# A change to a kernel

A Trainium2 kernel in raw Bass. Each change is traced through the code before it is run; then its result is given, and at the end why.

## The inputs

From the reference program:

~~~python
D_MODEL = 1024
BATCH = 1
SEQ = 512
DEPTH = 1
CHUNK = 64
Q_BLOCK = 128
DA_HEADS = 4
DA_HEAD_DIM = 64
DA_WIDTH = DA_HEADS * 2 * DA_HEAD_DIM
SB_HEADS = 8
SB_HEAD_DIM = 64
SB_WIDTH = SB_HEADS * SB_HEAD_DIM
MIX_WIDTH = DA_WIDTH + SB_WIDTH
IN_WIDTH = 3 * DA_WIDTH + 3 * SB_WIDTH
REL_BUCKETS = 32
REL_MAX_DIST = 128
N_GROUPS = 4
EXPERTS_PER_GROUP = 8
N_EXPERTS = N_GROUPS * EXPERTS_PER_GROUP
TOP_K = 2
EXPERT_HIDDEN = 512
MOE_BLOCK = 256
EPS = 1e-6
CTX_LEN = 256
GRID_W = 64
FOURIER_GROUPS = 4
FOURIER_GROUP_DIM = 128
FOURIER_WIDTH = FOURIER_GROUPS * FOURIER_GROUP_DIM
MLA_HEADS = 8
QK_NOPE_DIM = 64
QK_ROPE_DIM = 32
V_HEAD_DIM = 64
Q_LORA_RANK = 256
KV_LORA_RANK = 128
MIX_WIDTH_2 = FOURIER_WIDTH + MLA_HEADS * V_HEAD_DIM
KV_COL = FOURIER_WIDTH + Q_LORA_RANK
IN_WIDTH_2 = FOURIER_WIDTH + Q_LORA_RANK + KV_LORA_RANK + QK_ROPE_DIM
D_FF = -(-8 * D_MODEL // (3 * 256)) * 256
ROPE_BASE = 10000.0
NORM_EPS = 1e-6
_drawn_inputs = setup_inputs
def setup_inputs(seed=0):
    out = dict(first_inputs(seed))
    for name, value in second_inputs(seed + 1).items():
        if name != "x":
            out[name + "_2"] = value
    return out
def setup_inputs(seed=0):
    import zlib
    import numpy as np
    out = dict(_drawn_inputs(seed))
    spreads = {}
    factors = {'qn_g': 2.677,
     'kn_g': 3.153,
     'lam_q1': 62.068,
     'sb_out_g': 2.824,
     'b_router_g': 53.608,
     'b_router_e': 6.544,
     'ctx_2': 3.155,
     'g_q_a_2': 8.0,
     'g_kv_a_2': 2.978,
     'lam_k2': 2.77,
     'subln_g': 4.071,
     'g_ffn': 2.86,
     'b_ada_2': 3.83,
     'g_post_mix_2': 4.877,
     'g_pre_ffn_2': 3.261,
     'g_post_ffn_2': 4.54}
    for name, (base, spread) in spreads.items():
        noise = np.random.default_rng([zlib.crc32(name.encode()), seed]).standard_normal(out[name].shape)
        drawn = base * np.exp(spread * noise) if base else spread * noise
        out[name] = __import__('jax').numpy.asarray(drawn.astype(out[name].dtype))
    for name, factor in factors.items():
        out[name] = (out[name] * factor).astype(out[name].dtype)
    return out
~~~

## The kernel

This version passes the check below. Parts that the changes do not touch are left out, as marked.

~~~python
from contextlib import ExitStack
import numpy as np
import concourse.bass as bass
from concourse import mybir
F32 = mybir.dt.float32
F32R = mybir.dt.float32r
SBUF_BYTES = 229376
I32 = mybir.dt.int32
ALU = mybir.AluOpType
ACT = mybir.ActivationFunctionType
AX = mybir.AxisListType.X
EPS = 1e-6
NSLOT = 5
SLOT = 4096
CAP = 64
# ... lines 16 to 26 stand in the diff
    def __call__(self, ins):
        self.n += 1
        ins.then_inc(self.sem, 1)
        self.e.wait_ge(self.sem, self.n)
def bc(a, n):
    return a.unsqueeze(len(a.shape)).to_broadcast(list(a.shape) + [n])
# ... lines 33 to 36 left out
def mm(e, o, l, r, first, last):
    return e.matmul(o, l, r, start=first, stop=last, skip_group_check=True)
def acc(e, o, pairs):
    for k, (l, r) in enumerate(pairs):
        m = mm(e, o, l, r, k == 0, k == len(pairs) - 1)
    return m
# ... lines 43 to 50 left out
def body(nc, ctx, I, out):
    base, end = {}, [-(-(SBUF_BYTES - nc.sbuf_bytes_remaining) // 32) * 32]
    def sb(name, shape, dt=F32):
        base[name] = end[0]
        end[0] += -(-4 * int(np.prod(shape[1:])) // 32) * 32
        assert end[0] <= SBUF_BYTES
        return nc.alloc_sbuf_tensor_at(name, shape, dt, offset=base[name])
    def again(name, shape, on, at=0):
        return nc.alloc_sbuf_tensor_at(name, shape, F32R, offset=base[on] + 4 * at)
    def sem(name):
        return ctx.enter_context(nc.semaphore(name))
    ring = sb("ring", [128, NSLOT, SLOT])
    X = sb("X", [128, 4, 1024])
    B1 = sb("B1", [128, 4096])
    B23 = sb("B23", [128, 12288])
    B2, B3 = B23[:, 0:4096], B23[:, 4096:12288]
    TO = sb("TO", [128, 4096])
    TMP = sb("TMP", [128, 4096])
# ... lines 69 to 80 stand in the diff
    ones = CST[:, C_ONE:C_ONE + 128]
    ntri = CST[:, C_NTRI:C_NTRI + 128]
# ... lines 83 to 85 left out
    iota = CST[:, C_IOTA:C_IOTA + 128]
    iexp = CST[:, C_IE:C_IE + 32]
# ... lines 88 to 93 stand in the diff
        at[0] += n
        assert at[0] <= N_PARAM + 320
        return PRM[:, at[0] - n:at[0]]
    g_attn, g_ffn, g_pre, g_pref, g_post, g_postf = (prm(8) for _ in range(6))
    qg, kg, sbg, slg, kvg = (prm(1) for _ in range(5))
# ... lines 99 to 106 left out
    MOD = prm(96).rearrange("p (k r) -> p k r", r=2)
    Am = prm(16).rearrange("p (k r) -> p k r", r=2)
    Af = prm(8)
    GPm, GPf = prm(8), prm(8)
    ss, rs = prm(4), prm(4)
    sso, rso = prm(16), prm(16)
# ... lines 113 to 119 stand in the diff
    incl = prm(32)
    xn = B1[:, :].rearrange("p (t n) -> p t n", t=4)
    junk, JX = TMP[:, 0:1024], TMP[:, 1024:2048]
    OHB = TMP[0:32, 3072:3712]
    brs = B3[0:4, 6144:6784]
    HH, HL = (again(n, [128, 8, 512], o) for n, o in (("HH", "B23"), ("HL", "TO")))
# ... lines 126 to 132 stand in the diff
    NORM = [ring[:, 0, 1280:1792], LW[:, 0:512]]
# ... lines 134 to 164 left out
    OHX = B2[:, 1024:1536].rearrange("p (t n) -> p t n", t=4)
    XT = [B2[:, 1536 + 1024 * k:2560 + 1024 * k].rearrange("p (c n) -> p c n", c=8) for k in range(2)]
# ... lines 167 to 173 stand in the diff
    itf = small[:, 56:57]
    dat = [0]
    def tmp(*shape):
        n = int(np.prod(shape))
        w = TMP[:, dat[0]:dat[0] + n]
        dat[0] += n
        assert dat[0] <= 3584
        if len(shape) == 2:
            return w.rearrange("p (a b) -> p a b", a=shape[0])
        if len(shape) == 3:
            return w.rearrange("p (a b c) -> p a b c", a=shape[0], b=shape[1])
        return w
# ... lines 186 to 192 left out
    OX = [TMP[:, 256 * j:256 * j + 256].rearrange("p (t n) -> p t n", t=4) for j in range(2)]
# ... lines 194 to 204 stand in the diff
    FT = B3[:, 0:1281]
# ... lines 206 to 215 left out
    KB = [ring[0:96, 4, 768 * h:768 * h + 768] for h in range(5)] + [TO[0:96, 1024 + 768 * h:1792 + 768 * h] for h in range(3)]
    KR = KB[0][64:96, :]
    KVc = ring[:, 4, 3840:4096]
    kraw_c, kraw = TO[:, 3328:3584], TO[:, 3584:4096]
# ... lines 220 to 265 left out
    where, before, landed = [], [], []
# ... lines 267 to 284 left out
        before.append(max([j for j in range(i) if where[j] == k], default=None))
# ... lines 286 to 296 left out
    W1, W0 = slot(i1, 8, 416), slot(i0, 8, 512)
    WQ = slot(iw, 2, 768)
    WKV = slot_at(iw, 1536, 2560)
# ... lines 300 to 304 left out
    prm_in, cst_in, ohb_in, brow_out, tbr_in, zero_out = (
        sem(n) for n in ("prm_in", "cst_in", "ohb_in", "brow_out", "tbr_in", "zero_out"))
    x_sq, xs_act = sem("x_sq"), sem("xs_act")
    eps_set, zero_set, x_rstd, xn_act, xn_dve, qg_set, brow_mm, brow_cp = (
        sem(n) for n in ("eps_set", "zero_set", "x_rstd", "xn_act", "xn_dve", "qg_set", "brow_mm", "brow_cp"))
    xT_mm, hT_hi, hT_lo, proj_hi, proj_lo, proj_mm = (
        sem(n) for n in ("xT_mm", "hT_hi", "hT_lo", "proj_hi", "proj_lo", "proj_mm"))
    dn_act, dn_mm, dqk_out, dv_out, sq_out, sk_out, sv_out = (
        sem(n) for n in ("dn_act", "dn_mm", "dqk_out", "dv_out", "sq_out", "sk_out", "sv_out"))
    tb_set, lam_dot, lam_exp, lam_set, cs_exp, cs_set = (
        sem(n) for n in ("tb_set", "lam_dot", "lam_exp", "lam_set", "cs_exp", "cs_set"))
    da_r, da_q = sem("da_r"), sem("da_q")
    da_s, da_max, da_exp, da_w, da_T, da_wt, da_o, od_out = (
        sem(n) for n in ("da_s", "da_max", "da_exp", "da_w", "da_T", "da_wt", "da_o", "od_out"))
    ada_mm, ada_row, ada_T, ada_mod, mod_set = (sem(n) for n in ("ada_mm", "ada_row", "ada_T", "ada_mod", "mod_set"))
    tri_set, sb_z, sb_log, sb_relu, sb_lsel, sb_split, sb_s, sb_exp, sb_asel, sb_o, sb_oT = (
        sem(n) for n in ("tri_set", "sb_z", "sb_log", "sb_relu", "sb_lsel", "sb_split", "sb_s", "sb_exp", "sb_asel", "sb_o", "sb_oT"))
    sbn_act, sbn_mm, sbn_out, od_sq, od_rs, od_nrm, od_T, od_hi, od_lo, so_hi, so_lo = (
        sem(n) for n in ("sbn_act", "sbn_mm", "sbn_out", "od_sq", "od_rs", "od_nrm", "od_T", "od_hi", "od_lo", "so_hi", "so_lo"))
    wo_hi, wo_lo, wo_mm, x1 = (sem(n) for n in ("wo_hi", "wo_lo", "wo_mm", "x1"))
# ... lines 325 to 339 stand in the diff
                    ada_mm, ada_row, ada_T, ada_mod, tri_set, sb_z, sb_log, sb_relu, sb_lsel, sb_split, sb_s, sb_exp,
# ... lines 341 to 349 stand in the diff
        next(again_) for n in ("qr_mm", "q_dve", "q_act", "kr_mm", "kr_dve", "pos_mm", "pos_act", "pos_dve", "tu_mm", "tu_dve"))
    v_mm, v_act, k_mm, k_dve, k_act, kr_pool = (next(again_) for n in ("v_mm", "v_act", "k_mm", "k_dve", "k_act", "kr_pool"))
    dg_set, sp_mm, sp_cp, cw_mm, cw_cp, fi_mm, fi_cp, eo_set, fc_mm, fc_cp, ft_mm, ft_cp, fo_cp = (
        next(again_) for n in ("dg_set", "sp_mm", "sp_cp", "cw_mm", "cw_cp", "fi_mm", "fi_cp", "eo_set", "fc_mm", "fc_cp", "ft_mm", "ft_cp", "fo_cp"))
    ml_s, ml_max, ml_e, ml_n, ml_T, ml_pt, ml_o, ml_cat = (
        next(again_) for n in ("ml_s", "ml_max", "ml_e", "ml_n", "ml_T", "ml_pt", "ml_o", "ml_cat"))
    wout_mm, gm_act, gm_dve, x3_act, x3n = (next(again_) for n in ("wout_mm", "gm_act", "gm_dve", "x3_act", "x3n"))
    h3_T, h3_act, h3_dve, h3_hi, h3_lo = (next(again_) for n in ("h3_T", "h3_act", "h3_dve", "h3_hi", "h3_lo"))
    ws_hi, ws_lo, gu_mm, sg_act, at_dve, as_hi, as_lo, down_mm, gf_act, gf_dve = (
        next(again_) for n in ("ws_hi", "ws_lo", "gu_mm", "sg_act", "at_dve", "as_hi", "as_lo", "ffn_down_mm", "gf_act", "gf_dve"))
# ... lines 360 to 375 left out
    def passes(step):
        def go(e):
            n = e.alloc_register("passes")
            e.reg_load(n, SMI[0:1, 8:9])
            with e.If_ne(n, 0):
                with e.Fori(0, e.snap(n, min_val=1, max_val=NOVF)):
                    step(e)
        return go
    def sp_pass(e):
        for s in (go_dve, go_pe, go_act):
# ... lines 386 to 400 stand in the diff
            e.dma_start(slot_at(i, 0, items[i].shape[1]), items[i]).then_inc(slot_in[where[i]], 16)
        for t in range(4):
            e.dma_start(X[:, t, :], I["x"][0, 128 * t:128 * t + 128, :]).then_inc(x_in[t], 16)
# ... lines 404 to 427 left out
        load(I_EXP + 5)
# ... lines 429 to 434 stand in the diff
                e.dma_start(crows, I["ctx_2"][0].rearrange("(t p) n -> p t n", p=128)).then_inc(ctx_in, 16)
            e.wait_ge(*consumed(before[i]))
            load(i)
        e.wait_ge(up_mm, 12)
# ... lines 439 to 450 stand in the diff
        for i in range(I_OUT, len(items)):
            e.wait_ge(*consumed(before[i]))
            load(i)
        for k in range(4):
            for c, n in ((slice(0, 1024), 2),) if k < 3 else ((slice(0, 512), 2), (slice(512, 1024), 4)):
                e.wait_ge(gf_dve, 2 * k + n)
                e.dma_start(out[0, 128 * k:128 * k + 128, c], X[:, k, c]).then_inc(out_done, 16)
# ... lines 458 to 464 stand in the diff
            for g in (2, 1, 0):
# ... lines 466 to 469 left out
                if i >= 1:
                    e.wait_ge(sb_exp, 3 * (i - 1) + 3 - g)
# ... lines 472 to 483 stand in the diff
        for h in range(1, 8):
            e.tensor_copy(KB[h][64:96, :], KR).then_inc(kr_pool, 1)
    def pe_pass(e):
        e.wait_ge(go_pe, 1)
        e.sem_clear(go_pe)
# ... lines 489 to 494 stand in the diff
        e.wait_ge(ov_wb, 16)
# ... lines 496 to 502 left out
        m.then_inc(ov_pe, 1)
        e.wait_ge(ov_dve, 4)
        e.wait_ge(ov_w2, 16)
# ... lines 506 to 511 stand in the diff
        for k in range(4):
# ... lines 513 to 759 left out
        def gather(p):
            k = p % 2
            e.wait_ge(oh_set, 3 * p + 3)
            if p == 0:
                e.wait_ge(h2n, 4)
            for n in range(2):
                if p:
                    e.wait_ge(ga_xt, 2 * p - 1 + n)
                for q in range(4):
# ... lines 769 to 774 stand in the diff
            e.wait_ge(up_hg, x + 1)
            for f in range(4):
                t = e.transpose(P[4][:, 64 * f:64 * f + 64], HG[x % 2][:, 128 * f:128 * f + 128], ident[0:64, 0:64])
            t.then_inc(hg_T, 1)
        def ctx_cols(c):
            if c:
# ... lines 781 to 786 stand in the diff
            t.then_inc(cT_mm, 1)
        gather(0)
        for x in range(NE + 1):
            if x < NE:
                i = I_EXP + 3 * x
                w13, b = [slot_at(i + k, 0, 4096).rearrange("p (w c n) -> p w c n", w=2, c=4) for k in range(2)], 2 + x % 2
                if x % 2 == 0:
                    e.wait_ge(ga_xt, x + 2)
                if x >= 2:
# ... lines 796 to 801 stand in the diff
                        e.wait_ge(slot_in[where[i + 1]], landed[i + 1])
# ... lines 803 to 807 left out
# ... lines 808 to 823 stand in the diff
                    for h in range(2):
                        m = mm(e, P[b][64 * h:64 * h + 64, :], HT[y % 2][:, f, :], w2[:, f, 512 * h:512 * h + 512], f == 0, f == 3)
# ... lines 826 to 858 stand in the diff
                    e.wait_ge((hT_dve, hT_act)[c // 4], 13 + c % 4)
                t = mm(e, P[m], W1[:, c, 128 * m:128 * m + 128], hT[:, c, :], c == 0, c == 7)
# ... lines 861 to 1089 left out
                down(18 + q, k, (9 + q // 2) % 2, q % 2)
# ... lines 1091 to 1099 stand in the diff
            e.add_instruction(mybir.InstLoadActFuncSet(
                name=nc.get_next_instruction_name(), engine=e.engine, act_func_set_id=LN_EXP, ins=[], outs=[]))
        def ln(dst, src, n):
            return e.activation(dst, src, ACT.Ln, scale=1.0 / n, bias=epsc[0:src.shape[0], :])
        def rsqrt(dst):
            return e.activation(dst, dst, ACT.Exp, scale=-0.5)
# ... lines 1106 to 1132 left out
        for c in range(8):
            e.wait_ge(xT_mm, c + 1)
# ... lines 1135 to 1147 stand in the diff
                e.activation(sq[:, n - 1, :], P[n - 1], ACT.Copy, scale=0.125).then_inc(sq_out, 1)
# ... lines 1149 to 1291 left out
        e.wait_ge(si_set, 1)
        for x in range(NE + 1):
            if x == 24:
# ... lines 1295 to 1301 stand in the diff
                rsqrt(rso[:, 0:2]).then_inc(cr_act, 1)
            if x < NE:
                if x:
# ... lines 1305 to 1343 stand in the diff
            e.wait_ge(xo_act, 4 * k + 2)
# ... lines 1345 to 1353 stand in the diff
            e.activation(QSQ[m], P[m], ACT.Square).then_inc(qa_act, 1)
        e.wait_ge(qn_mm, 1)
        ln(qden, P[4], 256).then_inc(qa_act, 1)
# ... lines 1357 to 1516 left out
    def v_pass(e):
        e.wait_ge(go_dve, 1)
        e.sem_clear(go_dve)
        step = Steps(e, ov_step)
# ... lines 1521 to 1539 stand in the diff
            return e.tensor_tensor(dst, src, high, ALU.subtract)
        def times(dst, src, s, other, op1):
            return e.scalar_tensor_tensor(out=dst, in0=src, scalar=s, in1=other, op0=ALU.mult, op1=op1)
# ... lines 1543 to 1575 left out
        for n in range(16):
# ... lines 1577 to 1587 left out
            if n == 1:
# ... lines 1589 to 1594 left out
                step = Steps(e, cs_set)
# ... lines 1596 to 1600 left out
            if 5 <= n <= 8:
                if n == 5:
                    e.wait_ge(brow_out, 16)
                e.wait_ge(proj_mm, n)
# ... lines 1605 to 1611 stand in the diff
        e.wait_ge(qg_set, 1)
# ... lines 1613 to 1728 left out
        step = Steps(e, rt_step)
# ... lines 1730 to 1753 left out
        step(e.scalar_tensor_tensor(out=l8b, in0=oh1, scalar=NEG, in1=l8, op0=ALU.mult, op1=ALU.add))
# ... lines 1755 to 1758 left out
        ej, wk, rank, S0, cnt, cond = tmp(2, 4), tmp(2, 4, 32), tmp(2, 4), tmp(2, 4), tmp(32), tmp(2, 4)
# ... lines 1760 to 1770 left out
        def one_hot(p):
            k = p % 2
            if p >= 2:
                e.wait_ge(ga_mm, 2 * p - 2)
            if p:
                e.wait_ge(oh_set, 3 * p)
            for j, dst in ((0, OH[k]), (1, OHX)):
                e.scalar_tensor_tensor(out=dst, in0=bc((S if p else S0)[:, j, :], 128), scalar=-128.0 * p, in1=mid(iota, 4),
                                       op0=ALU.add, op1=ALU.is_equal).then_inc(oh_set, 1)
            e.wait_ge(oh_set, 3 * p + 2)
            e.tensor_tensor(OH[k], OH[k], OHX, ALU.add).then_inc(oh_set, 1)
# ... lines 1782 to 1797 left out
        step(e.tensor_scalar(dn_, e2, 1.0, None, ALU.add))
# ... lines 1799 to 1804 stand in the diff
            step(e.memset(z[:, 0:16], 0.0))
        tt(cmp, bc(cnt, 7), mid(thr, 32), ALU.is_gt)
        red(own, cmp, ALU.add)
        step(e.tensor_copy(nov[0][:, 16:48], own))
        for k, sh in enumerate((1, 2, 4, 8, 16)):
# ... lines 1810 to 1816 stand in the diff
        red(tj, cm, ALU.add)
# ... lines 1818 to 1821 left out
        tt(ov, ov, cond, ALU.mult)
# ... lines 1823 to 1831 stand in the diff
            e.wait_ge(up_sl, x + 1)
            e.tensor_tensor(HG[x % 2], P[2 + x % 2][0:64, :], SL, ALU.mult).then_inc(up_hg, 1)
        def hidden_cols(y):
            if y >= 2:
                e.wait_ge(dn_mm2, y - 1)
            e.wait_ge(hg_T, y + 1)
            e.tensor_copy(HT[y % 2], P[4][:, 0:256].rearrange("p (f n) -> p f n", f=4)).then_inc(ht_cp, 1)
        def ctx_cols(c):
            e.wait_ge(cT_mm, c // 2 + 1)
            for d in range(2):
                e.tensor_scalar(hcT[:, c + d, :], P[5][:, 256 * d:256 * d + 256], Am[:, c + d, 1:2], MOD[:, c + d, 1:2],
                                ALU.mult, ALU.add).then_inc(cT_dve, 1)
        for x in range(NE + 1):
            if x == 24:
# ... lines 1846 to 1892 stand in the diff
# ... lines 1893 to 2052 left out
def constants():
# ... lines 2054 to 2067 left out
    c[:, C_I99:C_I99 + 8] = np.arange(8)[None, :] - 99
# ... lines 2069 to 2074 stand in the diff
    n = np.abs(rel)
# ... lines 2076 to 2094 left out
    return {"CST": c, "OHB": ohb, "FT": ft, "ROPE": np.tile(rope, (4, 1))}
# ... lines 2096 to 2114 left out
        wr.reshape(8, 128, 64).transpose(1, 0, 2).reshape(128, 512), rb], axis=1))
# ... lines 2116 to 2143 left out
    arrays, I = {}, {}
# ... lines 2145 to 2151 left out
        I[n] = nc.dram_tensor(f"in_{n}", a.shape, mybir.dt.from_np(a.dtype), kind="ExternalInput").ap()
# ... lines 2153 to 2156 left out
~~~

## The check

Each version is built for the chip and then run in the instruction-level simulator with its race detector on. The run must end, and the outputs must be finite and agree with the reference within bounds. A version can fail by a data race, a semaphore race, a deadlock, NaN or inf, wrong values, a read of memory that it has not written, or a refusal by the build. The simulator fills memory that was never written with NaN and refuses most reads of bytes that still belong to an earlier tile.

## Change 1, to the kernel above

~~~diff
--- before.py
+++ after.py
@@ -16,11 +16,13 @@
 NE = 32
 NOVF = 15
 NTILE = NE + NOVF
+NCOL = NTILE + 1
+NOBODY = 99999.0
 NEG = -1e30
 LN_EXP = 6
 N_PARAM = 927
-C_ID, C_BLK, C_ONE, C_NTRI, C_NONE, C_STRI, C_REV, C_IOTA, C_IE, C_THR, C_PERM, C_I99, C_THH, C_FOLD, C_END = (
-    0, 128, 256, 384, 512, 640, 768, 896, 1024, 1056, 1064, 1192, 1200, 1208, 1272)
+C_ID, C_BLK, C_ONE, C_NTRI, C_NONE, C_STRI, C_REV, C_IOTA, C_IE, C_THR, C_PERM, C_I99, C_THH, C_FOLD, C_TOK, C_END = (
+    0, 128, 256, 384, 512, 640, 768, 896, 1024, 1056, 1064, 1192, 1200, 1208, 1272, 1276)
 class Steps:
     def __init__(self, e, sem):
         self.e, self.sem, self.n = e, sem, 0
@@ -69,12 +71,13 @@
     CST = sb("CST", [128, C_END])
     PRM = sb("PRM", [128, N_PARAM + 320])
     LW = sb("LW", [128, 512])
-    SMI = sb("SMI", [128, 12], I32)
+    SMI = sb("SMI", [128, 28], I32)
     MISC = sb("MISC", [128, 448])
     ps = ctx.enter_context(nc.psum_tensor("ps", [128, 8, 512], F32))
     psf = ps[:, :, :].rearrange("p b n -> p (b n)")
     P = [ps[:, b, :] for b in range(8)]
-    ydram = nc.dram_tensor("yslots", (NTILE * CAP, 1024), F32, kind="Internal").ap()
+    tdram = nc.dram_tensor("table", (CAP * NCOL, 2), F32, kind="Internal").ap()
+    xndram = nc.dram_tensor("xnormed", (512, 1024), F32, kind="Internal").ap()
     bdram = nc.dram_tensor("biasrow", (4, 640), F32, kind="Internal").ap()
     ident = CST[:, C_ID:C_ID + 128]
     blk = CST[:, C_BLK:C_BLK + 128]
@@ -88,6 +91,7 @@
     thr, thh = CST[:, C_THR:C_THR + 7], CST[:, C_THH:C_THH + 7]
     i99 = CST[:, C_I99:C_I99 + 8]
     perm = CST[:, C_PERM:C_PERM + 128]
+    tok = CST[:, C_TOK:C_TOK + 4]
     fold, fold_t = (CST[:, C_FOLD + 32 * k:C_FOLD + 32 * k + 32] for k in range(2))
     at = [0]
     def prm(n):
@@ -113,7 +117,6 @@
     nlam = prm(1)
     lt = prm(4)
     mx, nm, zz, rz = (prm(6) for _ in range(4))
-    gate = prm(8).rearrange("p (j t) -> p j t", j=2)
     S = prm(8).rearrange("p (j t) -> p j t", j=2)
     small = prm(64)
     epsc = prm(1)
@@ -126,7 +129,7 @@
     dq, dk, sq, sk = (B3[:, 2048 * m:2048 * m + 2048].rearrange("p (m n) -> p m n", m=4) for m in range(4))
     dv = B1[:, 0:2048].rearrange("p (t n) -> p t n", t=4)
     sv = B1[:, 2048:4096].rearrange("p (t n) -> p t n", t=4)
-    ZERO = B1[0:64, 0:1024]
+    INIT = B1[0:64, 0:2 * NCOL].rearrange("p (n w) -> p n w", w=2)
     ADA_AT = {1: 0, 4: 1, 6: 2, 9: 3, 11: 4, 13: 5}
     SK_BANKS, DV_BANKS = (4, 5, 6, 3), (4, 5, 6, 3)
     UH, UL = ([again(f"{n}{k}", [128, 1024], "ring", SLOT * 3 + 2048 * k + a) for k in range(2)] for n, a in (("UH", 0), ("UL", 1024)))
@@ -167,7 +170,14 @@
     SL = TMP[0:64, 0:512]
     HG = [TMP[0:64, 512 + 512 * k:1024 + 512 * k] for k in range(2)]
     HT = [TMP[:, 1536 + 256 * k:1792 + 256 * k].rearrange("p (f n) -> p f n", f=4) for k in range(2)]
-    YS = [TMP[:, 2048 + 512 * k:2560 + 512 * k] for k in range(2)]
+    YH, YL = again("YH", [128, 512], "TMP", 2048), again("YL", [128, 512], "TMP", 2560)
+    XG = [TMP[:, 3072:4096], B2[:, 0:1024]]
+    OHT = [again(f"OHT{k}", [128, 512], "B23", 1024 + 2560 * k) for k in range(2)]
+    TAB = MISC[:, 0:2 * NCOL].rearrange("p (n w) -> p n w", w=2)
+    SRC = MISC[:, 96:112].rearrange("p (t j w) -> p t j w", t=4, j=2)
+    gate = SRC[:, :, :, 1].rearrange("p t j -> p j t")
+    IDX = SMI[:, 12:28]
+    place_of = LW[:, 0:512]
     hcT = TO[:, 0:2048].rearrange("p (c n) -> p c n", c=8)
     crows = TO[:, 2048:4096].rearrange("p (t n) -> p t n", t=2)
     SI = SMI[:, 0:8].rearrange("p (j t) -> p j t", j=2)
@@ -194,11 +204,11 @@
     XX = TMP[:, 512:1024].rearrange("p (c n) -> p c n", c=8)
     SX, HX, YX = TMP[0:64, 1024:1536], TMP[0:64, 1536:2048], TMP[:, 2304:2816]
     TX = TMP[:, 2048:2304].rearrange("p (f n) -> p f n", f=4)
-    cell = small[0:1, 57:59]
+    cell = small[0:1, 57:58]
     cmpx = small[0:1, 0:32]
     basex = small[:, 60:61]
-    icell = SMI[0:1, 9:11]
-    GB = [B3[:, 1024 * k:1024 * k + 1024] for k in range(8)]
+    icell = SMI[0:1, 9:10]
+    OGX, OGT = TMP[:, 2816:3072].rearrange("p (t n) -> p t n", t=4), TMP[:, 3072:3584]
     jc = TMP[:, 0:1024]
     hT = B1[:, :].rearrange("p (c n) -> p c n", c=8)
     DR = [B2[:, 128 * k:128 * k + 128] for k in range(4)]
@@ -325,15 +335,17 @@
     h2_sq, h2_rs, h2_T, h2c_act, h2c_dve, h2n, lg_mm, lg_cp, lg_T, rt_step, ms_set, rank_mm, s0_set = (
         sem(n) for n in ("h2_sq", "h2_rs", "h2_T", "h2c_act", "h2c_dve", "h2n", "lg_mm", "lg_cp", "lg_T", "rt_step", "ms_set", "rank_mm", "s0_set"))
     eg_sub, e2_sub, eg_exp, gate_set, si_set = (sem(n) for n in ("eg_sub", "e2_sub", "eg_exp", "gate_set", "si_set"))
-    oh_set, ga_mm, ga_xt, up_mm, up_sl, up_hg, hg_T, ht_cp, dn_mm2, ys_cp = (
-        sem(n) for n in ("oh_set", "ga_mm", "ga_xt", "up_mm", "up_sl", "up_hg", "hg_T", "ht_cp", "down_mm", "ys_cp"))
-    y_out = [sem("y0_out"), sem("y1_out")]
+    oh_set, ga_mm, ga_xt, up_mm, up_sl, up_hg, hg_T, ht_cp, dn_mm2, yh_set, yl_set = (
+        sem(n) for n in ("oh_set", "ga_mm", "ga_xt", "up_mm", "up_sl", "up_hg", "hg_T", "ht_cp", "down_mm", "yh_set", "yl_set"))
+    tbl_out, tbl_in, idx_set, xn_out, xg_zero, row_set, cm_mm, cm_add = (
+        sem(n) for n in ("tbl_out", "tbl_in", "idx_set", "xn_out", "xg_zero", "row_set", "cm_mm", "cm_add"))
+    xg_in = [sem("xg0_in"), sem("xg1_in")]
     up_half = sem("up_half")
     cleared = sem("cleared")
     ctx_in, cr_act, cr_dve, cT_mm, cT_dve = (sem(n) for n in ("ctx_in", "cr_act", "cr_dve", "cT_mm", "cT_dve"))
     cx_mm, cx_act, cx_dve = (sem(n) for n in ("cx_mm", "cx_act", "cx_dve"))
-    go_dve, go_pe, go_act, ov_dve, ov_pe, ov_act, ov_wa, ov_wb, ov_w2, ov_y, ov_step, ov_done = (
-        sem(n) for n in ("go_dve", "go_pe", "go_act", "ov_dve", "ov_pe", "ov_act", "ov_wa", "ov_wb", "ov_w2", "ov_y", "ov_step", "ov_done"))
+    go_dve, go_pe, go_act, ov_dve, ov_pe, ov_act, ov_wa, ov_wb, ov_w2, ov_step, ov_done = (
+        sem(n) for n in ("go_dve", "go_pe", "go_act", "ov_dve", "ov_pe", "ov_act", "ov_wa", "ov_wb", "ov_w2", "ov_step", "ov_done"))
     spent = x_in + [prm_in, cst_in, ohb_in, brow_out, tbr_in, zero_out, eps_set, x_rstd, x_sq, xs_act, xn_act, xn_dve, qg_set, brow_mm, brow_cp,
                     xT_mm, hT_hi, hT_lo, proj_hi, proj_lo, proj_mm, dn_act, dn_mm, dqk_out, dv_out, sq_out, sk_out, sv_out,
                     tb_set, lam_dot, lam_exp, lam_set, cs_exp, cs_set, da_s, da_max, da_exp, da_w, da_q, da_r, da_T, da_wt, da_o, od_out,
@@ -341,9 +353,8 @@
                     sb_asel, sb_oT, sbn_act, sbn_mm, sbn_out, od_sq, od_rs, od_nrm, od_T, od_hi, od_lo, so_hi, so_lo, wo_hi, x1,
                     sb_o, wo_lo, wo_mm, h2_sq, h2_rs, h2_T, h2c_act, h2c_dve, lg_mm, lg_cp, lg_T]
     again_ = iter(spent)
-    gb_in = [next(again_) for n in range(8)]
     ft_in, rope_in, out_done = (next(again_) for n in ("ft_in", "rope_in", "out_done"))
-    xo, xo_act, xo_T, hT_dve, hT_act = (next(again_) for n in ("xo", "xo_act", "xo_T", "hT_dve", "hT_act"))
+    xo_act, xo_T, hT_dve, hT_act = (next(again_) for n in ("xo_act", "xo_T", "hT_dve", "hT_act"))
     qa_mm, qa_act, qa_dve, qn_mm, kv_mm, kr_act, kvn_act, kvn_mm, kvn_dve = (
         next(again_) for n in ("qa_mm", "qa_act", "qa_dve", "qn_mm", "kv_mm", "kr_act", "kvn_act", "kvn_mm", "kvn_dve"))
     qr_mm, q_dve, q_act, kr_mm, kr_dve, pos_mm, pos_act, pos_dve, tu_mm, tu_dve = (
@@ -386,15 +397,11 @@
             e.sem_inc(s, 1)
         e.wait_ge(ov_dve, 1)
         x = e.value_load(icell[:, 0:1], min_val=0, max_val=NE - 1)
-        y = e.value_load(icell[:, 1:2], min_val=NE * CAP, max_val=(NTILE - 1) * CAP)
         for h, w_in in enumerate((ov_wa, ov_wb)):
             e.dma_start(WX[h], I["w13"].rearrange("(e h) p n -> h e p n", h=2)[h, bass.ds(x, 1)].rearrange("e p n -> p (e n)")).then_inc(w_in, 16)
         e.dma_start(WX[2], I["w2"][bass.ds(x, 1)].rearrange("e p n -> p (e n)")).then_inc(ov_w2, 16)
-        e.wait_ge(ov_act, 2)
-        for h in range(2):
-            e.dma_start(ydram[bass.ds(y, CAP), 512 * h:512 * h + 512], YX[64 * h:64 * h + 64, :]).then_inc(ov_y, 16)
-        e.wait_ge(ov_y, 32)
-        for s in (ov_dve, ov_pe, ov_act, ov_wa, ov_wb, ov_w2, ov_y):
+        e.wait_ge(ov_dve, 6)
+        for s in (ov_dve, ov_pe, ov_act, ov_wa, ov_wb, ov_w2):
             e.sem_clear(s)
     def sync(e):
         def load(i):
@@ -429,6 +436,8 @@
         load(I_EXP + 6)
         e.wait_ge(lg_mm, 1)
         load(I_EXP + 7)
+        e.wait_ge(h2n, 4)
+        e.dma_start(xndram.rearrange("(t p) n -> p t n", p=128), xn).then_inc(xn_out, 16)
         for i in range(I_EXP + 8, i0):
             if i == I_EXP + 72:
                 e.wait_ge(*consumed(last_in_TO))
@@ -439,12 +448,10 @@
         for s in spent:
             e.sem_clear(s)
         e.nop().then_inc(cleared, 1)
-        for k in range(2):
-            e.wait_ge(y_out[k], NE * 16)
+        e.wait_ge(dn_mm2, NE)
         e.wait_ge(si_set, 1)
         passes(sp_pass)(e)
         e.nop().then_inc(ov_done, 1)
-        e.wait_ge(xo, 8)
         load(i0)
         e.dma_start(FT, I["FT"]).then_inc(ft_in, 16)
         e.dma_start(TMP[:, 3072:4096], I["ROPE"]).then_inc(rope_in, 16)
@@ -458,7 +465,8 @@
         e.wait_ge(out_done, 16 * 5)
     def gpsimd(e):
         e.wait_ge(xT_mm, 8)
-        e.memset(ZERO, 0.0).then_inc(zero_set, 1)
+        e.memset(INIT[:, :, 0], NOBODY).then_inc(zero_set, 1)
+        e.memset(INIT[:, :, 1], 0.0).then_inc(zero_set, 1)
         def select(d):
             return e.affine_select(out=d, in_=d, compare_op=ALU.is_gt, fill=0.0, base=0, pattern=[[1, 128]], channel_multiplier=-1)
         for i in range(9):
@@ -472,12 +480,20 @@
                     for c in blocks[g]:
                         select(AE[(i - 1) % 3][:, off[c]:off[c] + 128]).then_inc(sb_asel, 1)
         e.wait_ge(si_set, 1)
-        e.wait_ge(gate_set, 1)
-        e.wait_ge(ov_done, 1)
+        e.wait_ge(gate_set, 2)
         for k in range(4):
             for j in range(2):
-                e.indirect_dma_start(out=GB[2 * k + j], out_offset=None, in_=ydram,
-                                     in_offset=bass.IndirectOffsetOnAxis(ap=SI[:, j, k:k + 1], axis=0)).then_inc(gb_in[2 * k + j], 16)
+                e.indirect_dma_start(out=tdram, out_offset=bass.IndirectOffsetOnAxis(ap=SI[:, j, k:k + 1], axis=0),
+                                     in_=SRC[:, k, j, :], in_offset=None).then_inc(tbl_out, 16)
+        e.wait_ge(idx_set, 2)
+        e.wait_ge(xn_out, 16)
+        for p in range(2, NE // 2):
+            e.wait_ge(ga_mm, 2 * p - 2)
+            e.memset(XG[p % 2], 0.0).then_inc(xg_zero, 1)
+            e.wait_ge(xg_zero, p - 1)
+            e.indirect_dma_start(out=XG[p % 2], out_offset=None, in_=xndram, in_offset=bass.IndirectOffsetOnAxis(ap=IDX[:, p:p + 1], axis=0),
+                                 bounds_check=511, oob_is_err=False).then_inc(xg_in[p % 2], 16)
+        e.wait_ge(cleared, 1)
         e.wait_ge(kr_dve, 3)
         e.wait_ge(cx_dve, 3)
         e.wait_ge(qa_dve, 2)
@@ -489,6 +505,10 @@
         e.wait_ge(ov_dve, 1)
         for c in range(8):
             m = acc(e, P[0][:, 64 * c:64 * c + 64], [(xn[:, i, 128 * c:128 * c + 128], OX[0][:, i, :]) for i in range(4)])
+        m.then_inc(ov_pe, 1)
+        for k in range(4):
+            for d in range(2):
+                m = mm(e, P[5][64 * d:64 * d + 64, 128 * k:128 * k + 128], OGX[:, k, :], ident, True, True)
         m.then_inc(ov_pe, 1)
         e.wait_ge(ov_dve, 2)
         e.wait_ge(ov_wa, 16)
@@ -506,6 +526,12 @@
         for f in range(4):
             for h in range(2):
                 m = mm(e, P[6][64 * h:64 * h + 64, :], TX[:, f, :], WX2[:, f, 512 * h:512 * h + 512], f == 0, f == 3)
+        m.then_inc(ov_pe, 1)
+        e.wait_ge(ov_dve, 5)
+        e.wait_ge(ov_act, 2)
+        for k in range(4):
+            for h in range(2):
+                m = mm(e, P[2 * k + h], OGT[64 * h:64 * h + 64, 128 * k:128 * k + 128], YX[64 * h:64 * h + 64, :], True, True)
         m.then_inc(ov_pe, 1)
     def tensor(e):
         e.wait_ge(cst_in, 16)
@@ -769,6 +795,31 @@
                     c = 4 * n + q
                     m = acc(e, P[n][:, 128 * q:128 * q + 128], [(xn[:, i, 128 * c:128 * c + 128], OH[k][:, i, :]) for i in range(4)])
                 m.then_inc(ga_mm, 1)
+        def turn_in(p):
+            e.wait_ge(xg_in[p % 2], 16 * (p // 2))
+            e.wait_ge(ga_xt, 2 * p)
+            e.wait_ge(cm_add, 8 * (2 * p - 2))
+            for n in range(2):
+                for q in range(4):
+                    c = 4 * n + q
+                    t = e.transpose(P[n][:, 128 * q:128 * q + 128], XG[p % 2][:, 128 * c:128 * c + 128], ident)
+                t.then_inc(ga_mm, 1)
+        def banks_of(y, k):
+            return (0, 1) if k % 2 else (5, 6 + y % 2)
+        def combine(y, k):
+            if k == 0:
+                e.wait_ge(row_set, y + 1)
+                e.wait_ge(yl_set, y + 1)
+                if y in (24, 25):
+                    e.wait_ge(cT_dve, 4 * (y - 23))
+                if y:
+                    e.wait_ge(cm_add, 8 * y - 2)
+            elif k > 1 or y:
+                e.wait_ge(cm_add, 8 * y + 2 * k - 2 if k > 1 else 8 * y)
+            for w, first in ((YH, True), (YL, False)):
+                for h in range(2):
+                    m = mm(e, P[banks_of(y, k)[h]], OHT[y % 2][64 * h:64 * h + 64, 128 * k:128 * k + 128], w[64 * h:64 * h + 64, :], first, not first)
+            m.then_inc(cm_mm, 1)
         def turn(x):
             if x:
                 e.wait_ge(ht_cp, x)
@@ -781,6 +832,8 @@
                 e.wait_ge(cT_dve, c)
             else:
                 e.wait_ge(cr_dve, 2)
+            if c % 4 == 0:
+                e.wait_ge(cm_add, 8 * (23 + c // 4) + 6)
             for d in range(2):
                 for k in range(2):
                     t = e.transpose(P[5][:, 256 * d + 128 * k:256 * d + 128 * k + 128], crows[:, k, 128 * (c + d):128 * (c + d) + 128], ident)
@@ -796,6 +849,8 @@
                     e.wait_ge(up_hg, x - 1)
                 e.wait_ge(slot_in[where[i]], landed[i])
                 for c in range(8):
+                    if x >= 2 and c in (2, 3, 5, 6):
+                        combine(x - 2, (2, 3, 5, 6).index(c))
                     if c == 4 and x:
                         turn(x - 1)
                     if c == 4:
@@ -808,16 +863,20 @@
                 m.then_inc(up_mm, 1)
             else:
                 turn(x - 1)
+                for k in range(4):
+                    combine(x - 2, k)
             if x in (25, 26):
                 ctx_cols(4 * (x - 25))
-            if x % 2 == 1 and x + 1 < NE:
-                gather(x // 2 + 1)
+            if x == 1:
+                gather(1)
+            elif x % 2 == 1 and x + 1 < NE:
+                turn_in(x // 2 + 1)
             if x >= 1:
                 y = x - 1
                 i, b = I_EXP + 3 * y + 2, 6 + y % 2
                 w2 = slot(i, 4, 1024)
                 if y >= 2:
-                    e.wait_ge(ys_cp, y - 1)
+                    e.wait_ge(cm_add, 8 * y - 8)
                 e.wait_ge(slot_in[where[i]], landed[i])
                 e.wait_ge(ht_cp, y + 1)
                 for f in range(4):
@@ -826,33 +885,46 @@
                 m.then_inc(dn_mm2, 1)
             if x in (25, 26):
                 ctx_cols(4 * (x - 25) + 2)
+        for k in range(4):
+            combine(NE - 1, k)
+        e.wait_ge(si_set, 1)
+        passes(pe_pass)(e)
+        e.wait_ge(ov_done, 1)
         def small_keys(b, src, n):
             for c in range(8):
                 m = mm(e, P[b][32 * (c % 4):32 * (c % 4) + 32, 0:n], W1[:, c, 384:416], src[:, c, :], c < 4, c >= 4)
             return m
+        def turn_x(k):
+            b = 0 if k % 2 == 0 else 6
+            e.wait_ge(xo_act, 4 * k + 4)
+            if k == 0:
+                e.wait_ge(cm_add, 8 * NE)
+            if k >= 2:
+                e.wait_ge(hT_dve, 4 * k - 4)
+                e.wait_ge(hT_act, 4 * k - 4)
+            for h in range(2):
+                for q in range(4):
+                    m = mm(e, P[b + h][:, 128 * q:128 * q + 128], X[:, k, 512 * h + 128 * q:512 * h + 128 * q + 128], DR[k], True, True)
+                m.then_inc(xo_T, 1)
         e.wait_ge(cleared, 1)
         e.wait_ge(slot_in[where[i1]], landed[i1])
         e.wait_ge(cT_dve, 8)
-        acc(e, P[0][:, 0:256], [(W1[:, c, 256:384], hcT[:, c, :]) for c in range(8)]).then_inc(cx_mm, 1)
-        small_keys(1, hcT, 256).then_inc(cx_mm, 1)
+        acc(e, P[2][:, 0:256], [(W1[:, c, 256:384], hcT[:, c, :]) for c in range(8)]).then_inc(cx_mm, 1)
+        small_keys(3, hcT, 256).then_inc(cx_mm, 1)
+        turn_x(0)
         e.wait_ge(cx_act, 1)
-        mm(e, P[2][:, 0:256], ones, LW[:, 0:256], True, True).then_inc(cx_mm, 1)
+        mm(e, P[4][:, 0:256], ones, LW[:, 0:256], True, True).then_inc(cx_mm, 1)
         e.wait_ge(cx_dve, 1)
-        mm(e, P[1][64:96, 0:256], fold, kraw_c, True, True).then_inc(cx_mm, 1)
+        mm(e, P[3][64:96, 0:256], fold, kraw_c, True, True).then_inc(cx_mm, 1)
+        turn_x(1)
+        turn_x(2)
         e.wait_ge(slot_in[where[iw]], landed[iw])
         e.wait_ge(cx_dve, 2)
         for m in range(4):
-            mm(e, P[3 + m][:, 0:256], WKV[:, 128 * m:128 * m + 128], KVc, True, True).then_inc(cx_mm, 1)
+            mm(e, P[5 - m // 2][:, 256 * (m % 2):256 * (m % 2) + 256], WKV[:, 128 * m:128 * m + 128], KVc, True, True).then_inc(cx_mm, 1)
+        turn_x(3)
         e.wait_ge(cx_dve, 7)
         e.wait_ge(cx_act, 7)
-        e.wait_ge(si_set, 1)
-        passes(pe_pass)(e)
-        for k in range(4):
-            e.wait_ge(xo_act, 4 * k + 4)
-            for h in range(2):
-                for q in range(4):
-                    m = mm(e, P[2 * k + h][:, 128 * q:128 * q + 128], X[:, k, 512 * h + 128 * q:512 * h + 128 * q + 128], DR[k], True, True)
-                m.then_inc(xo_T, 1)
         for m in range(2):
             for c in range(8):
                 if m == 0:
@@ -1091,9 +1163,9 @@
     def act_pass(e):
         e.wait_ge(go_act, 1)
         e.sem_clear(go_act)
-        e.wait_ge(ov_pe, 2)
+        e.wait_ge(ov_pe, 3)
         e.activation(SX, P[2][64:128, :], ACT.Silu).then_inc(ov_act, 1)
-        e.wait_ge(ov_pe, 4)
+        e.wait_ge(ov_pe, 5)
         e.activation(YX, P[6], ACT.Copy).then_inc(ov_act, 1)
     def scalar(e):
         def ln_exp_table():
@@ -1135,13 +1207,11 @@
             e.activation(HH[:, c, :], P[c], ACT.Identity, scale=g_attn[:, c:c + 1]).then_inc(hT_hi, 1)
         for n in range(16):
             if n == 1:
-                e.wait_ge(zero_set, 1)
+                e.wait_ge(zero_set, 2)
+                e.dma_start(tdram.rearrange("(s n) w -> s (n w)", s=CAP), B1[0:64, 0:2 * NCOL]).then_inc(zero_out, 16)
                 e.wait_ge(lam_dot, 2)
                 e.activation(lt[:, 2:4], lt[:, 0:2], ACT.Exp).then_inc(lam_exp, 1)
                 e.activation(ce, cc, ACT.Exp, scale=-1.0).then_inc(cs_exp, 1)
-            if 1 <= n <= 8:
-                for q in range(2 * n - 2, min(2 * n, NOVF)):
-                    e.dma_start(ydram[CAP * (NE + q):CAP * (NE + q + 1), :], ZERO).then_inc(zero_out, 16)
             proj_high(n + 1)
             if 1 <= n <= 4:
                 e.wait_ge(proj_mm, n)
@@ -1295,7 +1365,7 @@
                 ln_exp_table()
                 e.wait_ge(ctx_in, 16)
                 for k in range(2):
-                    e.activation(TMP[:, 3072:4096], crows[:, k, :], ACT.Square, accum_out=sso[:, k:k + 1]).then_inc(cr_act, 1)
+                    e.activation(TO[:, 0:1024], crows[:, k, :], ACT.Square, accum_out=sso[:, k:k + 1]).then_inc(cr_act, 1)
                     e.wait_ge(cr_act, k + 1)
                 ln(rso[:, 0:2], sso[:, 0:2], 1024).then_inc(cr_act, 1)
                 e.wait_ge(cr_act, 3)
@@ -1305,39 +1375,26 @@
                     e.wait_ge(up_hg, x)
                 e.wait_ge(up_mm, x + 1)
                 e.activation(SL, P[2 + x % 2][64:128, :], ACT.Silu).then_inc(up_sl, 1)
+            if x == 1:
+                e.wait_ge(tbl_out, 128)
+                for h in range(2):
+                    e.dma_start(MISC[64 * h:64 * h + 64, 0:2 * NCOL], tdram.rearrange("(s n) w -> s (n w)", s=CAP)).then_inc(tbl_in, 16)
+                e.wait_ge(tbl_in, 32)
             if x >= 1:
                 y = x - 1
-                if y >= 2:
-                    e.wait_ge(y_out[y % 2], 32 * (y // 2))
+                if y:
+                    e.wait_ge(cm_mm, 4 * y)
+                    e.wait_ge(yl_set, y)
                 e.wait_ge(dn_mm2, y + 1)
-                e.activation(YS[y % 2], P[6 + y % 2], ACT.Copy).then_inc(ys_cp, 1)
-                e.wait_ge(ys_cp, y + 1)
-                for h in range(2):
-                    e.dma_start(ydram[CAP * y:CAP * y + CAP, 512 * h:512 * h + 512], YS[y % 2][64 * h:64 * h + 64, :]).then_inc(y_out[y % 2], 16)
-        ln_exp_table()
-        e.wait_ge(cleared, 1)
-        e.wait_ge(cx_mm, 1)
-        e.activation(LW[:, 0:256], P[0][:, 0:256], ACT.Square).then_inc(cx_act, 1)
-        e.wait_ge(cx_mm, 3)
-        ln(LW[:, 256:512], P[2][:, 0:256], 128).then_inc(cx_act, 1)
-        e.wait_ge(cx_act, 2)
-        rsqrt(LW[:, 256:512]).then_inc(cx_act, 1)
-        for m in range(4):
-            e.wait_ge(cx_mm, 5 + m)
-            e.activation(KB[2 * m + 1][0:64, 0:256], P[3 + m][64:128, 0:256], ACT.Copy).then_inc(cx_act, 1)
-        for k in range(2):
-            e.wait_ge(y_out[k], NE * 16)
-        e.wait_ge(cx_dve, 7)
+                e.activation(YH[:, :], P[6 + y % 2], ACT.Copy, scale=TAB[:, y, 1:2]).then_inc(yh_set, 1)
         passes(act_pass)(e)
         def turned_rows(k):
             e.wait_ge(xo_T, 2 * k + 2)
             for c in range(4, 8):
-                e.activation(hT[:, c, 128 * k:128 * k + 128], P[2 * k + 1][:, 128 * c - 512:128 * c - 384], ACT.Identity,
+                e.activation(hT[:, c, 128 * k:128 * k + 128], P[1 + 6 * (k % 2)][:, 128 * c - 512:128 * c - 384], ACT.Identity,
                              scale=Am[:, c, 0:1], bias=MOD[:, c, 0:1]).then_inc(hT_act, 1)
-        ln_exp_table()
-        e.wait_ge(ov_done, 1)
-        for k in range(4):
-            e.wait_ge(xo, 2 * k + 2)
+        def row_norm(k):
+            e.wait_ge(cm_add, 8 * NE - 6 + 2 * k)
             e.activation(jc, X[:, k, :], ACT.Square, accum_out=ss[:, k:k + 1]).then_inc(xo_act, 1)
             e.wait_ge(xo_act, 4 * k + 1)
             ln(rs[:, k:k + 1], ss[:, k:k + 1], 1024).then_inc(xo_act, 1)
@@ -1345,9 +1402,25 @@
             rsqrt(rs[:, k:k + 1]).then_inc(xo_act, 1)
             e.wait_ge(xo_act, 4 * k + 3)
             e.activation(DR[k], ident, ACT.Identity, scale=rs[:, k:k + 1]).then_inc(xo_act, 1)
-            if k >= 2:
-                turned_rows(k - 2)
+        ln_exp_table()
+        e.wait_ge(cleared, 1)
+        e.wait_ge(ov_done, 1)
+        row_norm(0)
+        row_norm(1)
+        e.wait_ge(cx_mm, 1)
+        e.activation(LW[:, 0:256], P[2][:, 0:256], ACT.Square).then_inc(cx_act, 1)
+        turned_rows(0)
+        e.wait_ge(cx_mm, 3)
+        ln(LW[:, 256:512], P[4][:, 0:256], 128).then_inc(cx_act, 1)
+        e.wait_ge(cx_act, 2)
+        rsqrt(LW[:, 256:512]).then_inc(cx_act, 1)
+        row_norm(2)
+        turned_rows(1)
+        row_norm(3)
         turned_rows(2)
+        for m in range(4):
+            e.wait_ge(cx_mm, 6 + 2 * (m // 2))
+            e.activation(KB[2 * m + 1][0:64, 0:256], P[5 - m // 2][64:128, 256 * (m % 2):256 * (m % 2) + 256], ACT.Copy).then_inc(cx_act, 1)
         turned_rows(3)
         for m in range(2):
             e.wait_ge(qa_mm, m + 1)
@@ -1521,19 +1594,24 @@
         step(e.tensor_scalar(itf, itf, 1.0, None, ALU.add))
         step(e.tensor_scalar(cmpx, incl[0:1, :], itf[0:1, :], None, ALU.is_le))
         step(e.tensor_reduce(cell[:, 0:1], cmpx, AX, ALU.add))
-        step(e.tensor_scalar(cell[:, 1:2], itf[0:1, :], float(CAP), float(NE * CAP), ALU.mult, ALU.add))
         step(e.tensor_copy(icell, cell))
         step(e.tensor_scalar(basex, itf, -float(CAP), -float(NE * CAP), ALU.mult, ALU.add))
         for j in range(2):
             step(e.scalar_tensor_tensor(out=OX[j], in0=bc(S[:, j, :], CAP), scalar=basex, in1=mid(iota[:, 0:CAP], 4),
                                         op0=ALU.add, op1=ALU.is_equal))
-        e.tensor_tensor(OX[0], OX[0], OX[1], ALU.add).then_inc(ov_dve, 1)
+        step(e.tensor_tensor(OGX, OX[0], bc(gate[:, 0, :], CAP), ALU.mult))
+        step(e.tensor_tensor(OX[0], OX[0], OX[1], ALU.add))
+        step(e.tensor_tensor(OX[1], OX[1], bc(gate[:, 1, :], CAP), ALU.mult))
+        e.tensor_tensor(OGX, OGX, OX[1], ALU.add).then_inc(ov_dve, 1)
         e.wait_ge(ov_pe, 1)
         e.tensor_tensor(XX, P[0].rearrange("p (c n) -> p c n", c=8), bc(g_ffn, CAP), ALU.mult).then_inc(ov_dve, 1)
         e.wait_ge(ov_act, 1)
         e.tensor_tensor(HX, P[2][0:64, :], SX, ALU.mult).then_inc(ov_dve, 1)
-        e.wait_ge(ov_pe, 3)
+        e.wait_ge(ov_pe, 4)
         e.tensor_copy(TX, P[4][:, 0:256].rearrange("p (f n) -> p f n", f=4)).then_inc(ov_dve, 1)
+        e.tensor_copy(OGT, P[5]).then_inc(ov_dve, 1)
+        e.wait_ge(ov_pe, 6)
+        e.tensor_tensor(X[:, :, :].rearrange("p t n -> p (t n)"), X[:, :, :].rearrange("p t n -> p (t n)"), psf, ALU.add).then_inc(ov_dve, 1)
         e.sem_clear(ov_step)
     def vector(e):
         def minus(dst, src, high):
@@ -1605,7 +1683,7 @@
                 e.tensor_copy(sk[:, n - 5, :], P[SK_BANKS[n - 5]]).then_inc(sk_out, 1)
             if n - 1 in ADA_AT:
                 ada_cols(ADA_AT[n - 1])
-        e.wait_ge(zero_out, 16 * NOVF)
+        e.wait_ge(zero_out, 16)
         e.wait_ge(proj_mm, 16)
         for k in range(4):
             e.tensor_copy(dv[:, k, :], P[DV_BANKS[k]]).then_inc(dv_out, 1)
@@ -1799,6 +1877,7 @@
         step(e.reciprocal(dn_, dn_))
         tt(gate[:, 0, :], pgs, dn_, ALU.mult)
         e.tensor_tensor(gate[:, 1, :], gate[:, 0, :], e2, ALU.mult).then_inc(gate_set, 1)
+        e.tensor_copy(SRC[:, :, :, 0], bc(tok, 2)).then_inc(gate_set, 1)
         cmp, own, excl = tmp(32, 7), tmp(32), tmp(32)
         nov = [tmp(48), tmp(48)]
         for z in nov:
@@ -1810,7 +1889,7 @@
             a = nov[k % 2]
             tt(incl if sh == 16 else nov[1 - k % 2][:, 16:48], a[:, 16:48], a[:, 16 - sh:48 - sh], ALU.add)
         tt(excl, incl, own, ALU.subtract)
-        ov, tj, cm = tmp(2, 4), tmp(2, 4), tmp(2, 4, 7)
+        ov, tj, cm, wide = tmp(2, 4), tmp(2, 4), tmp(2, 4, 7), tmp(2, 4)
         tt(wk, MM, each(excl), ALU.mult)
         red(ov, wk, ALU.add)
         tt(cm, bc(rank, 7), thh.unsqueeze(1).unsqueeze(1).to_broadcast([128, 2, 4, 7]), ALU.is_gt)
@@ -1823,9 +1902,29 @@
         tt(ov, ov, ej, ALU.add)
         tt(ov, ov, tj, ALU.subtract)
         step(e.scalar_tensor_tensor(out=S, in0=ov, scalar=float(CAP), in1=rank, op0=ALU.mult, op1=ALU.add))
-        step(e.tensor_copy(SI, S))
+        step(e.scalar_tensor_tensor(out=wide, in0=rank, scalar=float(NCOL), in1=ov, op0=ALU.mult, op1=ALU.add))
+        step(e.scalar_tensor_tensor(out=wide, in0=tj, scalar=float(1 - CAP * NCOL), in1=wide, op0=ALU.mult, op1=ALU.add))
+        step(e.tensor_copy(SI, wide))
+        for k in range(4):
+            step(e.tensor_scalar(place_of[:, 128 * k:128 * k + 128], iota, 128.0 * k, None, ALU.add))
         step(e.memset(itf, -1.0))
         e.tensor_copy(SMI[:, 8:9], incl[:, 31:32]).then_inc(si_set, 1)
+        def added(y, k):
+            e.wait_ge(cm_mm, 4 * y + k + 1)
+            if y:
+                e.wait_ge(cm_add, 8 * y - 6 + 2 * k)
+            else:
+                e.wait_ge(h2n, 4)
+            for h in range(2):
+                xs = X[:, k, 512 * h:512 * h + 512]
+                e.tensor_tensor(xs, P[((0, 1) if k % 2 else (5, 6 + y % 2))[h]], xs, ALU.add).then_inc(cm_add, 1)
+        def rows_of(y):
+            if y >= 2:
+                e.wait_ge(cm_mm, 4 * y - 4)
+            e.tensor_scalar(OHT[y % 2][:, :], place_of, TAB[:, y, 0:1], None, ALU.is_equal).then_inc(row_set, 1)
+        def y_low(y):
+            e.wait_ge(yh_set, y + 1)
+            times(YL[:, :], P[6 + y % 2], TAB[:, y, 1:2], YH[:, :], ALU.subtract).then_inc(yl_set, 1)
         def hidden(x):
             if x >= 2:
                 e.wait_ge(hg_T, x - 1)
@@ -1846,47 +1945,50 @@
                 e.wait_ge(cr_act, 4)
                 for k in range(2):
                     e.tensor_scalar(crows[:, k, :], crows[:, k, :], rso[:, k:k + 1], None, ALU.mult).then_inc(cr_dve, 1)
-            if x >= 1:
-                hidden_cols(x - 1)
+            for k in range(4):
+                if k == 2 and x >= 1:
+                    hidden_cols(x - 1)
+                if x >= 2:
+                    added(x - 2, k)
             if x < NE:
                 hidden(x)
-            if x % 2 == 0 and x + 2 < NE:
-                one_hot(x // 2 + 1)
+            if x == 0:
+                one_hot(1)
             if x in (25, 26):
                 ctx_cols(4 * (x - 25))
             if x % 2 == 1 and x + 1 < NE:
                 gathered(x // 2 + 1)
             if x in (25, 26):
                 ctx_cols(4 * (x - 25) + 2)
-        e.wait_ge(cleared, 1)
-        e.wait_ge(cx_mm, 2)
-        e.tensor_copy(kraw_c, P[1][:, 0:256]).then_inc(cx_dve, 1)
-        e.wait_ge(cx_act, 3)
-        times(KVc, P[0][:, 0:256], kvg, LW[:, 256:512], ALU.mult).then_inc(cx_dve, 1)
-        e.wait_ge(cx_mm, 4)
-        e.tensor_copy(KR[:, 0:256], P[1][64:96, 0:256]).then_inc(cx_dve, 1)
-        for m in range(4):
-            e.wait_ge(cx_mm, 5 + m)
-            e.tensor_copy(KB[2 * m][0:64, 0:256], P[3 + m][0:64, 0:256]).then_inc(cx_dve, 1)
-        for k in range(2):
-            e.wait_ge(y_out[k], NE * 16)
-        e.wait_ge(cx_act, 7)
+            if x == 1:
+                e.wait_ge(tbl_in, 32)
+                for h in range(2):
+                    r = slice(64 * h, 64 * h + 64)
+                    e.tensor_copy(IDX[r, :], TAB[r, h:NE:2, 0]).then_inc(idx_set, 1)
+            if x >= 1:
+                rows_of(x - 1)
+                y_low(x - 1)
+        for k in range(4):
+            added(NE - 1, k)
         passes(v_pass)(e)
         def turned_rows(k):
             e.wait_ge(xo_T, 2 * k + 1)
             for c in range(4):
-                e.tensor_scalar(hT[:, c, 128 * k:128 * k + 128], P[2 * k][:, 128 * c:128 * c + 128], Am[:, c, 0:1], MOD[:, c, 0:1],
+                e.tensor_scalar(hT[:, c, 128 * k:128 * k + 128], P[6 * (k % 2)][:, 128 * c:128 * c + 128], Am[:, c, 0:1], MOD[:, c, 0:1],
                                 ALU.mult, ALU.add).then_inc(hT_dve, 1)
-        e.wait_ge(h2n, 4)
-        for k in range(4):
-            for j in range(2):
-                if j:
-                    e.wait_ge(xo, 2 * k + 1)
-                e.wait_ge(gb_in[2 * k + j], 16)
-                times(X[:, k, :], GB[2 * k + j], gate[:, j, k:k + 1], X[:, k, :], ALU.add).then_inc(xo, 1)
-            if k >= 2:
-                turned_rows(k - 2)
+        e.wait_ge(cleared, 1)
+        e.wait_ge(cx_mm, 2)
+        e.tensor_copy(kraw_c, P[3][:, 0:256]).then_inc(cx_dve, 1)
+        turned_rows(0)
+        e.wait_ge(cx_act, 3)
+        times(KVc, P[2][:, 0:256], kvg, LW[:, 256:512], ALU.mult).then_inc(cx_dve, 1)
+        e.wait_ge(cx_mm, 4)
+        e.tensor_copy(KR[:, 0:256], P[3][64:96, 0:256]).then_inc(cx_dve, 1)
+        turned_rows(1)
         turned_rows(2)
+        for m in range(4):
+            e.wait_ge(cx_mm, 6 + 2 * (m // 2))
+            e.tensor_copy(KB[2 * m][0:64, 0:256], P[5 - m // 2][0:64, 256 * (m % 2):256 * (m % 2) + 256]).then_inc(cx_dve, 1)
         turned_rows(3)
         def copies(m, b, js, done):
             e.wait_ge(qr_mm, m + 1)
@@ -2069,6 +2171,7 @@
     for i in range(128):
         h = (i // 8) % 2
         c[i + 8 if h == 0 else i - 8, C_PERM + i] = -1 if h == 0 else 1
+    c[:, C_TOK:C_TOK + 4] = p[:, None] + 128 * np.arange(4)[None, :]
     c[:, C_FOLD:C_FOLD + 32] = np.tile(np.eye(32), (4, 1))
     c[:, C_FOLD + 32:C_FOLD + 64] = np.tile(c[0:32, C_PERM:C_PERM + 32], (4, 1))
     rel = np.arange(640) - 511
~~~

### Trace

1. The hunks in order.
 - Constants: NCOL = 48, NOBODY, C_TOK (4 columns).
 - Buffers: SMI 12→28; `ydram` becomes `tdram` (3072×2) and `xndram` (512×1024).
 - Views: `tok`; gate moves from PRM into SRC (MISC 96:112); INIT in B1; YH/YL, XG, OHT, TAB, IDX, `place_of`; one-column icell; OGX/OGT.
 - Semaphores: y_out, ys_cp, ov_y, xo, gb_in go; tbl_*, idx_set, xn_out, xg_*, row_set, cm_*, yh/yl_set come.
 - Sync: the pass ends on `ov_dve, 6`; xn is stored to DRAM; waits change to `dn_mm2, NE`.
 - GpSimd: two INIT memsets, eight scatters, gathers for p = 2..15.
 - PE: OGX transposes and a final product in the pass; turn_in, combine, turn_x; cx banks move.
 - ACT: table initialisation and load, scaled YH, reordered tail.
 - DVE: wide index, place_of, added, rows_of, y_low, tail.

2. Table index. `S` is 64·ov + rank with ov = tile − tj, so `wide` = 48·rank + tile − tj, and then `tj*(1 - CAP*NCOL)` gives 48·(rank − 64·tj) + tile. The largest index is 63·48 + 46 = 3070, below 3072. The view "(s n) w -> s (n w)" puts slot s, tile n at partition s, column n. SRC holds token `p + 128*t` and gate under (t, j), which matches SI[:, j, k].

3. Is the table initialised before it is scattered into? Both INIT words are memset, `zero_set, 2` precedes the DMA, and DVE waits `zero_out, 16` before the routing that sets si_set. GpSimd waits si_set and `gate_set, 2`. Eight scatters make 128, ACT waits `tbl_out, 128`, and both halves land at `tbl_in, 32`. All 48 columns were written. The eight scatters name different slots.

4. Gathers. `TAB[r, h:NE:2, 0]` gives 16 indices, tile 2p+h on half h. Empty slots hold 99999, above `bounds_check=511`, and the rows were memset first, with xg_zero reaching p − 1 before the DMA. p=2 waits ga_mm 2; p=3 waits 4, so gathers 0 and 1 have read whatever one-hots were there before XG[1] is overwritten; p=4 waits 6, after turn_in(2). turn_in waits 16 at p=2 and p=3, 32 at p=4, and 112 at p=15, the seventh DMA on that semaphore. Each buffer has its own semaphore and one DMA in flight. xn reaches DRAM after `h2n, 4`, and its row order t·128+p agrees with tok.

5. Does combine overrun a bank? Even k uses banks 5 and 6+y%2, odd k uses 0 and 1. At x=2, y=0: ga_xt 4 is waited at the trip's start, so gather(1)'s banks 0 and 1 have been read. For y=10, k=0 waits cm_add 78, which is added(9,2); k=1 waits 80, added(9,3); k=2 waits 82; k=3 waits 84. Down(y) waits 8y−8, all of combine(y−2), the bank's last user. turn_in(p) at x=2p−1 waits 8(2p−2), all of combine(2p−3). The two row halves h go to different banks, so row tiles never share one at once, as the Trainium skill's PSUM page demands.

6. The context columns share bank 5. At x=25, c=0 waits 8·23+6 = 190, which is added(23,2). combine(24) waits cT_dve 4 and combine(25) waits 8; ctx_cols adds two per call, so the counts are met.

7. Are YH, YL and OHT rewritten too soon? YH for y waits cm_mm 4y and yl_set y; y_low follows yh_set y+1 and so inherits cm_mm 4y. rows_of(y) waits 4y−4, the end of combine(y−2), whose OHT it overwrites. OHT0 lies on OHX, but one_hot(1) runs at x=0, and gathered(1) waits for the gather that needed it before rows_of(0).

8. Cycle test at trip x. Combine(x−2,0) needs row_set and yl_set from the end of DVE trip x−1, which needs YH(x−2) after down(x−2) in PE trip x−1. DVE does added 0 and 1, hidden_cols, added 2 and 3; PE does combine 0 and 1, turn, combine 2 and 3. The orders agree. At x=32 PE turns first, then combines; added(30,0) follows that, and combine(31) comes after down(31). No cycle.

9. The pass. ov_pe: gather 1, OGX turn 2, up 3, hidden transpose 4, down 5, product 6. ACT waits 3 and 5, DVE 1, 4, 6. ov_dve: OGX 1, XX 2, HX 3, TX 4, OGT 5, X 6. Before the final product fills all eight banks, PE waits `ov_dve, 5` and `ov_act, 2`, so banks 0, 2, 4, 5, 6 have been read. P[2k+h] matches flattened X. The addition has one PSUM input. Sync clears after ov_dve 6, when every wait is past. TMP: YX lies on YH/YL, but PE has finished combine(31); OGX on YL is written after DVE saw cm_mm 128.

10. Tail. turn_x(0) waits cm_add 256; turn_x(2) waits 4 on both hT counts and turn_x(3) waits 8. cx uses P2, P3, P4, then P5 and P4 for WKV; P4 is rewritten after cx_dve 2, which follows the ln read. ACT waits cx_mm 6 or 8, so both halves of a bank are done; ACT and DVE read different quadrants of it. ACT finishes row_norm(3) before waiting on WKV, so turn_x(3) is fed. Reused semaphores are touched after `cleared` on ACT, PE, DVE and GpSimd.

11. Removed waits. `xo, 8` guarded GB, which is gone; FT and ROPE go after dn_mm2 32, when XG is finished. ACT's square scratch moves to TO 0:1024, after ctx_in, which follows last_in_TO; hcT is written only after cr_dve.

12. Operand legality. YH uses `ACT.Copy` with a [128,1] scale, where the other column scales printed here use Identity. The Trainium skill's ScalarE page has ACTIVATE take scale as an immediate or pointer, and names no exception for Copy. The neighbours of MISC 0:112 and LW's earlier readers are in omitted lines; nothing printed conflicts.

13. Weighing. No printed count fails. The riskiest new access is combine's reuse of banks 0, 1, 5, 6 and 7, closed by `cm_add` with 8y−2, 8y, 8y+2k−2 and the down wait 8y−8. Residual doubt lies with the column-scaled Copy and the unseen MISC layout. The forecast is that it passes.

Verdict before the run: it passes the check (chance of passing: 72 in 100).

### Result

The version passed the check. It also gave the right result on a Trainium2 chip.

## Why change 1 passed

A near version failed with a data race:

~~~text
PsumBankConflict: PSUM bank conflict (core 0): DVE READ(ps) and the earlier PE WRITE(ps) both use PSUM bank 5, partitions 0-31, and nothing orders them: the earlier instruction is PE instruction #2983 and engine DVE is only synchronized with PE instructions through #2982.
Prior Instruction I-8655 :  PE Matmult out=[dt.float32@ps_set+2816:[[4096, 128], [1, 256]]] in=[dt.float32@ring_49_set+20224:[[20480, 128], [1, 256]], dt.float32@ring_49_set+9856:[[20480, 128], [1, 128]]] start_tensor_calc=True stop_tensor_calc=True tile_size=(128, 128) tile_position=(0, 0)  update:S[cx_mm]++1
[cut]
~~~

From that version to this one:

~~~diff
--- before.py
+++ after.py
@@ -890,4 +890,5 @@
         e.wait_ge(si_set, 1)
         passes(pe_pass)(e)
+        e.wait_ge(ov_done, 1)
         def small_keys(b, src, n):
             for c in range(8):
@@ -1419,5 +1420,5 @@
         turned_rows(2)
         for m in range(4):
-            e.wait_ge(cx_mm, 5 + m)
+            e.wait_ge(cx_mm, 6 + 2 * (m // 2))
             e.activation(KB[2 * m + 1][0:64, 0:256], P[5 - m // 2][64:128, 256 * (m % 2):256 * (m % 2) + 256], ACT.Copy).then_inc(cx_act, 1)
         turned_rows(3)
@@ -1987,5 +1988,5 @@
         turned_rows(2)
         for m in range(4):
-            e.wait_ge(cx_mm, 5 + m)
+            e.wait_ge(cx_mm, 6 + 2 * (m // 2))
             e.tensor_copy(KB[2 * m][0:64, 0:256], P[5 - m // 2][0:64, 256 * (m % 2):256 * (m % 2) + 256]).then_inc(cx_dve, 1)
         turned_rows(3)
~~~

The change packs four WKV products of 256 columns into two banks: `P[5 - m // 2][:, 256 * (m % 2):256 * (m % 2) + 256]`, so m = 0 and 1 fill bank 5, m = 2 and 3 bank 4. Four `cx_mm` increments come earlier (two from `hcT`, the `ones` product, `fold`), so the four products bring the count to 5, 6, 7, 8. DVE and ACT wait `6 + 2 * (m // 2)`: 6 for the first two copies, 8 for the last two. No copy starts while PE still has a write due in that bank.

The near version waited `5 + m`. DVE's first copy could start at 5, with m = 1 outstanding. The message shows this: PE's output is at ps+2816 = 5·512 + 256, the second half of bank 5, and DVE is synchronized with PE only through #2982, while the write is #2983. The columns differ, but the message's rule is bank and partitions. The Trainium skill's PSUM page says the same: bank × 32-partition quadrant, disjoint columns included. DVE's read covers partitions 0–63 and the product all 128, so they overlap. ACT's copies had the same early wait on partitions 64–127; the message names only DVE. No chip run of the near version is shown.

The repair also adds `e.wait_ge(ov_done, 1)` on PE. That line cannot order the product at #2983 against DVE's copy, so it is not the repair of the reported fault. It closes a separate gap: without it, when a pass runs, nothing printed keeps the first `cx_mm` products in banks 2 and 3 behind DVE's read of all eight banks at the end of the pass (`psf`).

The trace in hindsight. The forecast was right. Step 10 decided it: "ACT waits cx_mm 6 or 8, so both halves of a bank are done". It gave neither the count of four earlier increments nor DVE's identical wait. Steps 9 and 10 also did not name PE's `ov_done` wait, which keeps the tail's products off the banks that DVE reads last in the pass. Step 13 put the greatest risk in combine's banks instead. Recounted: 3070, 128, 112, 78/80/82/84, 190 and 256 all hold. Step 12 rested on left-out lines for MISC and LW, and step 4 on the hidden place of the one-hots; the pass settles these for the simulator. The chip result gives no sign of trouble from `ACT.Copy` with a column scale.

To carry over. When a change packs several matmul outputs into one PSUM bank, recount each reader's wait so that it covers the last write into that bank, in the partition quadrants it reads, that does not itself wait for the reader, not only the columns being read.
